# A change to a kernel

A Trainium2 kernel in raw Bass. Each change is traced through the code before it is run; then its result is given, and at the end why.

## The inputs

From the reference program:

~~~python
D_MODEL = 1024
BATCH = 1
SEQ = 128
DEPTH = 1
DEC_BATCH = 1
DEC_SEQ = 512
PAST_LEN = 128
GRID_W = 64
SSD_EXPAND = 2
SSD_D_INNER = SSD_EXPAND * D_MODEL
SSD_HEADDIM = 64
SSD_HEADS = SSD_D_INNER // SSD_HEADDIM
SSD_GROUPS = 8
D_STATE = 128
CONV_W = 5
CHUNK = 128
XBC_DIM = SSD_D_INNER + 2 * SSD_GROUPS * D_STATE
N_HEADS = 16
N_KV_HEADS = 4
HEAD_DIM = D_MODEL // N_HEADS
Q_BLOCK = 128
ROPE_THETA = 10000.0
N_KEYS = 128
N_EXPERTS = N_KEYS * N_KEYS
PEER_HEADS = 8
PEER_TOPK = 16
PEER_DQ = 256
TOK_BLOCK = 128
EPS = 1e-6
IN_SIZES = (SSD_D_INNER, XBC_DIM, SSD_HEADS, SSD_HEADS, N_HEADS * HEAD_DIM,
            N_KV_HEADS * HEAD_DIM, N_KV_HEADS * HEAD_DIM, D_MODEL, D_MODEL)
IN_DIM = SSD_D_INNER + XBC_DIM + 2 * SSD_HEADS + N_HEADS * HEAD_DIM + 2 * N_KV_HEADS * HEAD_DIM + 2 * D_MODEL
kernel_name = "hybrid_ssd_gqa_peer_diffusion_step"
~~~

The reference program's inputs, by name, type and shape:

~~~text
x_prompt: float32 [1, 128, 1024]
x_sample: float32 [1, 512, 1024]
cache_k: float32 [1, 1, 128, 4, 64]
cache_v: float32 [1, 1, 128, 4, 64]
state_ssm_fwd: float32 [1, 1, 32, 64, 128]
state_ssm_bwd: float32 [1, 1, 32, 64, 128]
c: float32 [1, 1024]
c_ctx: float32 [1024]
w_ada: float32 [1, 1024, 6144]
b_ada: float32 [1, 6144]
norm1_w: float32 [1, 1024]
norm2_w: float32 [1, 1024]
w_in: float32 [1, 1024, 9792]
conv_w: float32 [1, 5, 4096]
conv_b: float32 [1, 4096]
a_log_f: float32 [1, 32]
a_log_b: float32 [1, 32]
dt_bias_f: float32 [1, 32]
dt_bias_b: float32 [1, 32]
d_skip: float32 [1, 32]
ssd_norm_w: float32 [1, 2048]
w_ssd_out: float32 [1, 2048, 1024]
q_norm_w: float32 [1, 64]
k_norm_w: float32 [1, 64]
w_attn_out: float32 [1, 1024, 1024]
w_o: float32 [1, 1024, 1024]
w_pq: float32 [1, 1024, 2048]
peer_keys: float32 [1, 8, 2, 128, 128]
peer_u: float32 [1, 16384, 1024]
peer_v: float32 [1, 16384, 1024]
final_norm_w: float32 [1024]
~~~

## The kernel

This version passes the check below. Parts that the changes do not touch are left out, as marked.

~~~python
from contextlib import ExitStack
import concourse.bass as bass
from concourse import mybir
F32 = mybir.dt.float32
F32R = mybir.dt.float32r
U32 = mybir.dt.uint32
BF16 = mybir.dt.bfloat16
ALU = mybir.AluOpType
ACT = mybir.ActivationFunctionType
AX = mybir.AxisListType
P = 128
D = 1024
KD = D // P
T = 640
NT = T // P
TH = T // 2
EPS = 1e-6
UC = 256
HEADS, HP, NS, GROUPS = 32, 64, 128, 8
HPG = HEADS // GROUPS
DI = HEADS * HP
NH, NKV, HD = 16, 4, 64
PAST = 128
PH, TOPK, NKEYS = 8, 16, 128
SLOTS = PH * TOPK
NTS = 2
TS = NTS * P
TD = T - TS
NTD = NT - NTS
RING = 8
CW = 5
PAD = CW // 2
WC = P + PAD + 4 * P
WI = WC + 2 * PAD
N_TOK = 6
N_AT = 4
N_ZG = 16
N_SSD = 16
N_SO = 8
N_O = 4
N_PQ = 8
NPAIR = NKEYS // 2
EARLY = {n: i for i, n in enumerate(range(4, 60, 7))}
PAIR_OF = [n for n in range(NPAIR) if n not in EARLY]
PLAIN = {n: r for r, n in enumerate(PAIR_OF)}
N_PLAIN = len(PAIR_OF)
N_EXP = 2 * N_PLAIN
U_TOK = 0
U_SSD = U_TOK + N_TOK
U_AT = U_SSD + N_SSD
U_ZG = U_AT + N_AT
U_SO = U_ZG + N_ZG
# ... lines 53 to 58 stand in the diff
def group(t):
    return 0 if t == 0 else 1
class Stream:
    def __init__(self, nc, K):
        self.nc, self.K = nc, K
    def load(self, sp, n, slot):
        K = self.K
        if not (isinstance(n, int) and n < 2):
            sp.wait_ge(K.w_lo_done, n - 1)
        src = K.w_stream[bass.ds(n, 1), :, :].rearrange("o p c -> p (o c)")
        sp.dma_start(K.raw[slot][:, :], src).then_inc(K.w_loaded[slot], 16)
    def hi(self, act, n, slot, tensor_through=True):
        K = self.K
        act.wait_ge(K.w_loaded[slot], (n - slot + 2) * 8)
        if tensor_through:
            act.wait_ge(K.hilo_free, n + 1)
        self.nc.scalar.activation(K.whi[slot][:, :], K.raw[slot][:, :], ACT.Copy).then_inc(K.w_hi_done, 1)
    def lo(self, dve, n, slot):
        K = self.K
# ... lines 78 to 85 stand in the diff
    nc.tensor.matmul(out, lh, rl, start=False, stop=False)
    return nc.tensor.matmul(out, ll, rh, start=False, stop=last)
def phase_modulate(nc, K, ctx):
    S = Stream(nc, K)
    sem = K.phase_semaphores(ctx)
    sb = lambda n, s, d=F32: ctx.enter_context(nc.sbuf_tensor(n, s, d))
    qt, kt = K.QT[:, :, :].rearrange("p k t -> p (k t)"), K.KT[:, :, :].rearrange("p k t -> p (k t)")
    ada = ([K.raw[0], K.raw[1], qt[:, 0:8 * UC], qt[:, 8 * UC:16 * UC], kt[:, 0:8 * UC]]
           + [sb(f"m_ada{i}", [P, 8 * UC]) for i in range(3)])
    dtw = sb("m_dtw", [P, KD * 64])
    cT = sb("cT", [P, KD, 2])
    xT = sb("xT", [P, KD, T])
    sq = xT[:, :, :].rearrange("p k t -> p (k t)")[:, 0:D]
    ssq = sb("ssq", [P, NT])
    rstd = sb("rstd", [P, NT])
    b_col = sb("b_col", [P, 48])
    n1 = sb("n1", [P, KD])
    row = sb("m_row", [P, 2 * UC])
    modc = sb("modc", [P, 16, 2])
    with ExitStack() as x_ctx:
        xt = x_ctx.enter_context(nc.sbuf_tensor("xt", [P, NT, D], F32))
    dtwh, dtwl = sb("m_dtwh", [P, KD * 64], F32R), sb("m_dtwl", [P, KD * 64], F32R)
    dtT = K.decay[:, :, :].rearrange("p r x -> p (r x)")
    quarters = lambda bank: bank[:, :].rearrange("p (a c) -> p a c", a=4)
    ps_row, ps_col = K.bank[5], quarters(K.bank[6])
    ps_x = [[quarters(K.bank[b]) for b in pair] for pair in ((0, 1), (2, 3), (4, 7))]
    ps_dt = [K.bank[6], K.bank[7]]
    small = sem("m_small"); c_in = sem("m_c_in"); x_in = sem("m_x_in")
    ada_in = [sem(f"m_ada_in{u}") for u in range(8)]; ada_used = sem("m_ada_used"); row_zero = sem("m_row_zero")
    silu_done = sem("m_silu"); ident_done = sem("m_ident"); iota_done = sem("m_iota"); zeroed = sem("m_zeroed")
    sq_done = sem("m_sq"); ms_done = sem("m_ms"); rt_done = sem("m_rt"); rstd_done = sem("m_rstd")
    xn_done = sem("m_xn"); xT_done = sem("m_xT"); xT_ev = sem("m_xT_ev"); dt_mm = sem("m_dt_mm"); dt_ev = sem("m_dt_ev"); hf_done = sem("m_hf"); hhi_done = sem("m_hhi"); hlo_done = sem("m_hlo")
    dtw_in = sem("m_dtw_in"); dtw_hi = sem("m_dtw_hi"); dtw_lo = sem("m_dtw_lo")
    row_done = sem("m_row_done"); col_done = sem("m_col"); modc_done = sem("m_modc"); scale_done = sem("m_scale")
    block = K.block
    @block.sync
    def _(sp):
        K.enter(sp)
        sp.dma_start(cT[:, :, :], K.c_cols).then_inc(c_in, 16)
        sp.dma_start(xt[:, :, :], K.x.rearrange("(t p) d -> p t d", p=P)).then_inc(x_in, 16)
        for u in range(8):
            sp.dma_start(ada[u][:, :], K.w_ada[u]).then_inc(ada_in[u], 16)
        sp.dma_start(dtw[:, :], K.w_dt).then_inc(dtw_in, 16)
        sp.wait_ge(ada_used, 1)
        S.load(sp, 0, 0)
        S.load(sp, 1, 1)
        S.load(sp, 2, 0)
# ... lines 133 to 153 left out
    def _(act):
# ... lines 155 to 166 left out
        for t in range(NT):
            for h in range(2):
                act.wait_ge(xT_done, 2 * t + h + 1)
                nc.scalar.activation(xT[:, 4 * h:4 * h + 4, t * P:(t + 1) * P], ps_x[t % 3][h][:, :, :], ACT.Copy).then_inc(xT_ev, 1)
        act.wait_ge(ada_used, 2)
        nc.scalar.activation(row[:, :], ps_row[:, :], ACT.Copy).then_inc(row_done, 1)
        act.wait_ge(dtw_in, 16)
        act.wait_ge(xT_done, 2 * NT)
        nc.scalar.activation(dtwh[:, :], dtw[:, :], ACT.Copy).then_inc(dtw_hi, 1)
# ... lines 176 to 178 left out
        for kd in range(KD):
            for g, cols in ((group(0), slice(0, P)), (group(1), slice(P, T))):
                nc.scalar.activation(xT[:, kd, cols], xT[:, kd, cols], ACT.Identity, scale=K.mul1[:, kd, g:g + 1],
# ... lines 182 to 184 left out
        for h in range(2):
            nc.scalar.activation(dtT[0:64, h * TH:(h + 1) * TH], ps_dt[h][0:64, 0:TH], ACT.Copy).then_inc(dt_ev, 1)
        K.leave(act)
    @block.vector
    def _(dve):
# ... lines 190 to 218 left out
        S.lo(dve, 0, 0)
        for kd in range(KD):
            split(kd)
        S.lo(dve, 1, 1)
        K.leave(dve)
    K.x_turned, K.ada_taken, K.steps_split, K.steps_moved, K.lows_done = xT_done, ada_used, dtw_lo, dt_ev, hlo_done
    K.steps_mm, K.masks_made = dt_mm, iota_done
    @block.tensor
    def _(pe):
        K.enter(pe)
        pe.sem_inc(K.hilo_free, 2)
# ... lines 230 to 259 left out
        S.ready(pe, 0)
        wh, wl = (x[0][:, :].rearrange("p (k c) -> p k c", k=KD) for x in (K.whi, K.wlo))
# ... lines 262 to 273 left out
def phase_tokens(nc, K, ctx):
    S = Stream(nc, K)
    sem = K.phase_semaphores(ctx)
# ... lines 277 to 328 left out
    def _(sp):
# ... lines 330 to 358 left out
        S.load(sp, 3, 1)
        ada_load(1)
        S.load(sp, 4, 0)
        S.load(sp, 5, 1)
# ... lines 363 to 368 left out
        S.load(sp, 6, 0)
        S.load(sp, 7, 1)
        ada_load(3)
        S.load(sp, 8, 0)
# ... lines 373 to 401 left out
    def _(act):
        K.enter(act)
        def square(i, t):
# ... lines 405 to 407 left out
            if i == 2:
                nc.scalar.activation(K.vals[:, t, :], ps[t][:, n:2 * UC], ACT.Copy).then_inc(v_done, 1)
# ... lines 410 to 414 left out
        def evacuate(g):
# ... lines 416 to 423 left out
            nc.scalar.activation(out, ps_t[n % 2][:, :, :], ACT.Copy).then_inc(tr_ev, 1)
# ... lines 425 to 427 left out
        nc.scalar.activation(ex[:, :, :], ax[:, :, :], ACT.Exp, scale=-1.0).then_inc(ex_done, 1)
# ... lines 429 to 432 left out
        nc.scalar.activation(ex[:, :, :], logs[:, :, :], ACT.Exp, scale=-1.0).then_inc(inv_done, 1)
# ... lines 434 to 436 left out
        for i in range(PAIRS):
            if i == 1:
                act.wait_ge(sums_mm, 1)
                nc.scalar.activation(sums_row[:, :], ps_row[:, :], ACT.Copy).then_inc(sums_copied, 1)
# ... lines 441 to 453 left out
            if i == 0:
                act.wait_ge(ada_used, 2)
                nc.scalar.activation(row[:, :], ps_row[:, :], ACT.Copy).then_inc(row_ev, 1)
# ... lines 457 to 461 left out
            if i == 0:
                act.wait_ge(modc_done, 2)
                act.sem_inc(tr_ev, 1)
# ... lines 465 to 470 left out
    def _(dve):
# ... lines 472 to 547 left out
        S.lo(dve, 2, 0)
# ... lines 549 to 558 left out
        for i in range(PAIRS):
            for t in range(4):
                normed(i, t)
            if i < PAIRS - 1:
                S.lo(dve, 2 * i + 3, 1)
# ... lines 564 to 578 left out
            if i < PAIRS - 1:
                S.lo(dve, 2 * i + 4, 0)
# ... lines 581 to 585 left out
    def _(pe):
# ... lines 587 to 615 left out
        def first_piece():
            S.ready(pe, U_SSD)
            pe.wait_ge(x_read, NT * (PAIRS - 1) + 2)
            pe.wait_ge(v_done, 2)
            wh, wl = (x[0][:, :].rearrange("p (k c) -> p k c", k=KD)[:, :, 0:P] for x in (K.whi, K.wlo))
# ... lines 621 to 624 left out
        def unit(u):
            i, s = u // 2, u % 2
            S.ready(pe, u)
            wh, wl = (x[s][:, :].rearrange("p (k c) -> p k c", k=KD) for x in (K.whi, K.wlo))
# ... lines 629 to 679 left out
def phase_attention(nc, K, ctx):
    S = Stream(nc, K)
    sem = K.phase_semaphores(ctx)
# ... lines 683 to 718 left out
    def _(sp):
# ... lines 720 to 722 left out
        for g in range(GROUPS):
            S.load(sp, U_SSD + 2 * g + 3, 1)
            S.load(sp, U_SSD + 2 * g + 4, 0)
# ... lines 726 to 735 left out
    def _(pe):
# ... lines 737 to 776 left out
        def piece(p):
            m, half = p // 2, p % 2
            u = m // 2
            if p % 4 == 0:
                S.ready(pe, U_SSD + u)
            if half == 0 and m:
                pe.wait_ge(cin_done, m)
            wh, wl = (x[u % 2][:, :].rearrange("p (k c) -> p k c", k=KD) for x in (K.whi, K.wlo))
# ... lines 785 to 809 left out
    def _(dve):
# ... lines 811 to 850 left out
        for j in range(J + 2):
# ... lines 852 to 861 left out
            if j == 1:
                S.lo(dve, U_SSD + 1, 1)
            if j in LO_AT and j < J:
                S.lo(dve, U_SSD + LO_AT[j] + 2, LO_AT[j] % 2)
# ... lines 866 to 871 left out
        K.last_output = lambda dve: output(len(PARTS) - 1)
        K.last_convolution = last_convolution
        K.leave(dve)
    @block.scalar
    def _(act):
        K.enter(act)
        act.wait_ge(zero, 1)
        def exponentials(j, e):
# ... lines 880 to 882 left out
            ins = nc.scalar.activation(prob[j % 2][:, e, :], scores[:, e, :], ACT.Exp, bias=nb[:, j, e, 0:1], scale=SCALE,
                                       accum_out=sm[:, j, e, 0:1])
            if first(j):
                ins = nc.scalar.activation(prob0[:, e, :], scores0[:, e, :], ACT.Exp, bias=nb[:, j, e, 1:2], scale=SCALE,
                                           accum_out=sm[:, j, e, 1:2])
            ins.then_inc(exp_done, 1)
        def evacuate(j, e):
# ... lines 890 to 895 left out
            nc.scalar.activation(PT[i % 2][:, e, 0:4, at:at + P], ps_t[:, :, :], ACT.Copy)
            if first(j):
                nc.scalar.activation(PT0[:, e, :], first_turn, ACT.Copy)
            nc.scalar.activation(PT[i % 2][:, e, 4, at:at + P], last_turn, ACT.Copy).then_inc(ptev, 1)
        def conv_input(m):
            act.wait_ge(pj_mm, m + 1)
            if m % 2:
                act.sem_inc(K.hilo_free, 1)
            if m >= 2:
                act.wait_ge(conv_done, m - 1)
            nc.scalar.activation(cin[:, m % 2, PAD:PAD + P], ps_p[:, 0, 0:P], ACT.Copy)
            nc.scalar.activation(cin[:, m % 2, 2 * PAD + P:2 * PAD + TH], ps_p[:, 0, P:TH], ACT.Copy)
            nc.scalar.activation(cin[:, m % 2, 2 * PAD + TH:2 * PAD + T], ps_p[:, 1, 0:TH], ACT.Copy).then_inc(cin_done, 1)
# ... lines 909 to 924 left out
        K.last_silu = lambda act: silu(GROUPS - 1)
        K.leave(act)
    K.last_store, K.xc_out = (lambda sp: store_xc(sp, GROUPS - 1)), xc_out
    K.all_sums, K.outputs_copied = pv_done, oev
def phase_attn_out(nc, K, ctx):
    S = Stream(nc, K)
    sem = K.phase_semaphores(ctx)
# ... lines 932 to 939 left out
    def _(sp):
        K.enter(sp)
        K.last_store(sp)
        for i in range(N_AT):
            S.load(sp, U_AT + i + 3, (i + 1) % 2)
# ... lines 945 to 956 left out
    def _(pe):
        K.enter(pe)
        for i in range(N_AT):
            s = i % 2
            S.ready(pe, U_AT + i)
            if i >= 2:
                pe.wait_ge(ev_done, 4 * (i - 1))
            wh, wl = (x[s][:, :].rearrange("p (k c) -> p k c", k=KD) for x in (K.whi, K.wlo))
# ... lines 965 to 977 left out
    def _(act):
        K.enter(act)
        for q in range(4):
# ... lines 981 to 983 left out
            nc.scalar.activation(oT[0][:, 2 * q:2 * q + 2, :], K.QT[:, 2 * q:2 * q + 2, :], ACT.Copy).then_inc(oh_done, 1)
        S.hi(act, U_AT + 1, 1)
        K.last_silu(act)
        for i in range(N_AT):
# ... lines 988 to 990 left out
            for b in range(4):
                nc.scalar.activation(yb[i % 2][:, b, :], ps[i % 2][b][:, :], ACT.Copy).then_inc(ev_done, 1)
# ... lines 993 to 996 left out
    def _(dve):
# ... lines 998 to 1004 left out
        S.lo(dve, U_AT + 1, 1)
        K.last_convolution(dve)
        for i in range(N_AT - 1):
            S.lo(dve, U_AT + i + 2, i % 2)
        K.leave(dve)
    K.yb_evicted, K.yb_out = ev_done, out_done
def phase_ssd(nc, K, ctx):
    S = Stream(nc, K)
    sem = K.phase_semaphores(ctx)
# ... lines 1014 to 1074 left out
    def _(sp):
# ... lines 1076 to 1111 left out
        S.load(sp, U_ZG + 3, 1)
        for q in range(SLOTQ + 1):
# ... lines 1114 to 1119 left out
            if q >= 1:
# ... lines 1121 to 1125 left out
                for u in last_pieces(q - 1):
                    if u + 4 <= N_ZG + 2:
                        S.load(sp, U_ZG + u + 4, u % 2)
# ... lines 1129 to 1181 left out
    def _(pe):
# ... lines 1183 to 1219 left out
        def piece(u, i):
            s = u % 2
            if i == 0:
                S.ready(pe, U_ZG + u)
            wh, wl = (x[s][:, :].rearrange("p (k c) -> p k c", k=KD) for x in (K.whi, K.wlo))
# ... lines 1225 to 1267 left out
    def _(act):
        K.enter(act)
        def token_major(a):
# ... lines 1271 to 1275 left out
            nc.scalar.activation(xb[g % 2][:, c, :], ps_tr[:, :], ACT.Copy).then_inc(xb_done, 1)
        def chunk_states(a):
# ... lines 1278 to 1285 left out
            nc.scalar.activation(st[:, ORDER[k]], ps_st[:, :, :], ACT.Copy).then_inc(st_done, 1)
# ... lines 1287 to 1300 left out
        def evacuate(u, i):
            if u % 2 == 0:
# ... lines 1303 to 1309 left out
                nc.scalar.activation(z[:, i, :], ps_z[:, :], ACT.Copy).then_inc(z_copied, 1)
                if i == NT - 1:
                    act.sem_inc(K.hilo_free, 1)
                    act.wait_ge(z_copied, n + 1)
                    nc.scalar.activation(z[:, :, :], z[:, :, :], ACT.Silu).then_inc(z_silu, 1)
            elif i % 2:
# ... lines 1316 to 1319 left out
                nc.scalar.activation(gst[n % 2][:, :, :], ps_g[:, :, 0:TH], ACT.Copy).then_inc(g_copied, 1)
                if i == 3:
                    act.sem_inc(K.hilo_free, 1)
# ... lines 1323 to 1346 left out
    def _(dve):
# ... lines 1348 to 1387 left out
        for q in range(SLOTQ + 1):
            a, b, f = ssd_steps(q)
            if q == 1:
                S.lo(dve, U_ZG + 1, 1)
# ... lines 1392 to 1397 left out
            for u in last_pieces(q - 1):
                S.lo(dve, U_ZG + u + 2, u % 2)
        K.leave(dve)
def phase_ssd_out(nc, K, ctx):
    S = Stream(nc, K)
    sem = K.phase_semaphores(ctx)
# ... lines 1404 to 1408 left out
    K.merged_hi_last = sb("o_mhl", [P, 2, T], F32R)
# ... lines 1410 to 1415 left out
    K.merged_hi = sb("o_mh", [P, 6, T], F32R)
# ... lines 1417 to 1435 left out
    def _(sp):
# ... lines 1437 to 1449 left out
        S.load(sp, U_SO + 3, 1)
# ... lines 1451 to 1455 left out
        for c in range(4):
            if c:
                S.load(sp, U_SO + 2 * c + 3, 1)
            S.load(sp, U_SO + 2 * c + 4, 0)
# ... lines 1460 to 1464 left out
    def _(pe):
        K.enter(pe)
        pe.sem_inc(K.so_free, 8)
# ... lines 1468 to 1494 left out
        def weights(half):
            return [x[half][:, :].rearrange("p (k c) -> p k c", k=KD) for x in (K.whi, K.wlo)]
# ... lines 1497 to 1499 left out
        for kk in range(NK):
            half = kk // KD
            if kk % KD == 0:
                S.ready(pe, U_SO + half)
# ... lines 1504 to 1512 left out
        for c in range(1, 4):
            pe.wait_ge(K.so_free, 4 * c + 4)
            for half in range(2):
                S.ready(pe, 2 * c + (U_SO + half))
# ... lines 1517 to 1534 left out
    def _(act):
        K.enter(act)
        def high(k):
            for b in range(2):
                act.wait_ge(tr_done, 2 * k + b + 1)
                nc.scalar.activation(K.yT[0][:, k, columns(b)], tr_bank(k, b)[:, 0:width(b)], ACT.Copy, scale=wc[:, k:k + 1]).then_inc(hi_done, 1)
        def merged_high(c):
            act.wait_ge(added, c + 1)
            nc.scalar.activation(merged_high_of(c), K.merged[:, 2 * c:2 * c + 2, :], ACT.Copy).then_inc(mh, 1)
# ... lines 1544 to 1546 left out
        for t in range(NT):
            nc.scalar.activation(diag[:, t, :], K.ident[:, :], ACT.Copy, scale=ss[:, t:t + 1]).then_inc(diag_done, 1)
# ... lines 1549 to 1551 left out
        for h in range(2):
            nc.scalar.activation(rrow[:, h * TH:(h + 1) * TH], ps[1][2 + h][:, 0:TH], ACT.Copy).then_inc(row_done, 1)
# ... lines 1554 to 1572 left out
    def _(dve):
# ... lines 1574 to 1589 left out
        for k in range(NK):
            low(k)
            if k == 14:
                S.lo(dve, U_SO + 2, 0)
        for c in range(4):
            s = c % 2
            if c:
                S.lo(dve, 2 * c + (U_SO + 2), 0)
# ... lines 1598 to 1610 left out
            if c < 3:
                S.lo(dve, 2 * c + (U_SO + 3), 1)
        merged_low(3)
        S.lo(dve, U_O + 1, 1)
        K.leave(dve)
    K.all_products, K.merged_split = mm_done, ml
def phase_mix_out(nc, K, ctx):
    S = Stream(nc, K)
    sem = K.phase_semaphores(ctx)
# ... lines 1620 to 1641 left out
    def _(sp):
# ... lines 1643 to 1647 left out
        for n in range(U_O, U_PQ - 1):
            S.load(sp, n + 3, (n + 3) % 2)
        for t in range(NT):
            sp.wait_ge(res, NT + t + 1)
            sp.dma_start(K.x2_dram[t * P:(t + 1) * P, :], x[:, t, :]).then_inc(x_out, 16)
            if t == 2:
                S.load(sp, U_PQ + 2, U_PQ % 2)
# ... lines 1655 to 1665 left out
    def _(pe):
# ... lines 1667 to 1676 left out
        for n in range(U_O, U_PQ):
            i, s = (n - U_O) // 2, n % 2
            S.ready(pe, n)
            wh, wl = (w[s][:, :].rearrange("p (k c) -> p k c", k=KD) for w in (K.whi, K.wlo))
# ... lines 1681 to 1692 left out
            for t in range(NT - 1 if n == U_O else 0, NT):
# ... lines 1694 to 1699 left out
                if n == U_PQ - 1 and 2 <= t < NT - 1:
# ... lines 1701 to 1704 left out
        K.last_transposes = lambda pe: transposes(NT - 1)
        K.leave(pe)
    @block.scalar
    def _(act):
# ... lines 1709 to 1719 left out
        def root(t):
            act.wait_ge(ms_done, t + 1)
            nc.scalar.activation(ss[:, 0, t:t + 1], ss[:, 0, t:t + 1], ACT.Sqrt, scale=1.0 / D).then_inc(rt_done, 1)
        def modulated(t):
            for kd in range(KD):
                n = half(t, kd // 4)
                act.wait_ge(tr_done, n + 1)
                nc.scalar.activation(hf(t)[:, kd, :], ps_x[n % 3][:, kd % 4, :], ACT.Identity,
                                     scale=K.mul2[:, kd, group(t):group(t) + 1],
                                     bias=K.add2[:, kd, group(t):group(t) + 1]).then_inc(hf_done, 1)
        for n in range(U_O, U_PQ - 1):
# ... lines 1731 to 1750 left out
        S.hi(act, U_PQ + 1, 1)
        K.leave(act)
    @block.vector
    def _(dve):
# ... lines 1755 to 1781 left out
        for t in range(NT):
            residual(0, t)
            if t == 0:
                S.lo(dve, U_O + 2, 0)
        S.lo(dve, U_O + 3, 1)
# ... lines 1787 to 1791 left out
        S.lo(dve, U_PQ, 0)
# ... lines 1793 to 1803 left out
    K.rows_scaled, K.rows_split, K.rows_out = scaled, hl, x_out
def phase_route(nc, K, ctx):
    S = Stream(nc, K)
    sem = K.phase_semaphores(ctx)
    sb = lambda n, s, d=F32: ctx.enter_context(nc.sbuf_tensor(n, s, d))
    LOW = -3.0e38
    keys = sb("r_keys", [P, 2 * PH, NKEYS])
    q = [sb(f"r_q{i}", [P, 2, T]) for i in range(2)]
    sc = [sb(f"r_sc{i}", [P, NT, 2, NKEYS]) for i in range(2)]
    v16 = sb("r_v16", [P, NT, 2, TOPK]); i16 = sb("r_i16", [P, NT, 2, TOPK], U32); f16 = sb("r_f16", [P, NT, 2, TOPK], BF16)
    NC = 64
    cand = sb("r_cand", [P, NT, NC])
    bv = sb("r_bv", [P, NT, TOPK])
    ki = sb("r_ki", [P, 3, NT, TOPK], U32); kf = sb("r_kf", [P, 3, NT * TOPK])
    ka = sb("r_ka", [P, 3, NT * TOPK]); kp = sb("r_kp", [P, 2, NT * TOPK]); kc = sb("r_kc", [P, 2, NT, TOPK], BF16)
    name = sb("r_name", [P, 2, TOPK]); names = sb("r_names", [P, 2, TOPK, TOPK], BF16)
    eq = sb("r_eq", [P, 2, NT, TOPK, TOPK], BF16)
    fr = sb("r_fr", [P, 2, NT, TOPK, TOPK], BF16); f_done = sem("r_f_done"); fr_done = sem("r_fr_done"); bs = sb("r_bs", [P, NT, TOPK]); be = sb("r_be", [P, NT, TOPK])
    sm = sb("r_sm", [P, NT])
    slots = sb("r_slots", [P, 3, NT, SLOTS])
    PART = (slice(0, TS), slice(TS, T))
    BLOCKS = [(0, 1, 3, 8), (24, 4, 4, 4), (40, 8, 8, 1), (48, 0, 1, 16)]
    ps_S = ctx.enter_context(nc.psum_tensor("r_psS", [P, 2, TS], F32))
    ps_D = [ctx.enter_context(nc.psum_tensor(f"r_psD{m}", [P, TD], F32)) for m in range(2)]
    ps = [ps_S[:, 0, :], ps_D[0][:, :], ps_S[:, 1, :], ps_D[1][:, :]]
    ps_k = [ctx.enter_context(nc.psum_tensor(f"r_pk{i}", [P, 2, 2, NKEYS], F32)) for i in range(3)]
    ps_u = [ctx.enter_context(nc.psum_tensor(f"r_pu{m}", [P, TD], F32)) for m in range(2)]
    ps_t = ps_u[1][:, :].rearrange("p (r c) -> p r c", r=3)
    HALVES = 2 * len(EARLY)
    HELD = (1, 2, 2, 2, 2, 2, 2, 2)
    behind_queries = lambda h: range(sum(HELD[:h]), sum(HELD[:h]) + min(h, 1))
    behind_scores = lambda h: range(sum(HELD[:h]) + min(h, 1), sum(HELD[:h + 1]))
    LATE = range(sum(HELD), HALVES)
    low = K.merged_lo[:, :, :].rearrange("p k t -> p (k t)")
    uh, ul = ([low[:, (2 * r + m) * KD * P:(2 * r + m + 1) * KD * P].rearrange("p (k c) -> p k c", k=KD) for m in range(2)] for r in range(2))
    uh_done = sem("r_uh_done"); ul_done = sem("r_ul_done")
    ur = [sb(f"r_ur{m}", [P, KD, P]) for m in range(2)]
    ua = [sb(f"r_ua{m}", [P, TD]) for m in range(2)]
    u_in = [sem("r_u_in0"), sem("r_u_in1")]; u_mm = sem("r_u_mm"); u_ev = sem("r_u_ev"); a_out = [sem("r_a_out0"), sem("r_a_out1")]
    k_in = sem("r_k_in"); mm_done = sem("r_mm"); q_done = sem("r_q_done"); sc_mm = sem("r_sc_mm"); sc_done = sem("r_sc_done")
    x_eq = sem("r_x_eq"); x_mul = sem("r_x_mul"); x_sum = sem("r_x_sum"); x_done = sem("r_x_done")
    LOOKED_UP = PH - 1; named = sem("r_named")
    chain = sem("r_chain"); top_done = sem("r_top"); sub_done = sem("r_sub"); be_done = sem("r_be_done"); slot_done = sem("r_slot")
    tr_done = sem("r_tr"); ev_done = sem("r_ev")
    def load_early(queue, i):
        queue.dma_start(ur[i % 2][:, :, :].rearrange("p k c -> p (k c)"), K.u_early[i // 2, i % 2]).then_inc(u_in[i % 2], 16)
    block = K.block
    @block.sync
    def _(sp):
        K.enter(sp)
# ... lines 1854 to 1861 stand in the diff
        K.enter(pool)
        def early_lo(i):
            m = i % 2
            pool.wait_ge(uh_done, i + 1)
# ... lines 1866 to 1877 stand in the diff
            nc.gpsimd.tensor_tensor(found, found, fr[:, :, :, :, :].rearrange("p c t e k -> p (c t) (e k)"), ALU.mult).then_inc(x_mul, 1)
            pool.wait_ge(x_mul, h + 1)
            for i, n in enumerate((8 * TOPK, 4 * TOPK, 2 * TOPK)):
                nc.gpsimd.tensor_tensor(found[:, :, 0:n], found[:, :, 0:n], found[:, :, n:2 * n], ALU.add).then_inc(x_sum, 1)
                pool.wait_ge(x_sum, 3 * h + i + 1)
            pair = found.rearrange("p (c t) n -> p c t n", c=2)
# ... lines 1884 to 1896 stand in the diff
            def product(m, sides):
                cols = slice(m * P, (m + 1) * P)
                for k in range(KD):
                    for lhs, r, first, last in ((wh, 0, k == 0, False), (wh, 1, False, False), (wl, 0, False, k == KD - 1)):
                        for side in sides:
                            mm = nc.tensor.matmul(ps[2 * m + side], lhs[:, k, cols], (K.h2S, K.h2D)[side][r][:, k, :], start=first, stop=last)
                return mm
            if h == 0:
                pe.wait_ge(K.rows_scaled, NT + 1)
                pe.wait_ge(K.rows_split, NTS)
                product(0, (0,))
                K.last_transposes(pe)
                product(1, (0,))
                pe.wait_ge(K.rows_scaled, 2 * NT)
                pe.wait_ge(K.rows_split, NT)
            for m in range(2):
                mm = product(m, (0, 1) if h else (1,))
            mm.then_inc(mm_done, 1)
        def scores(h, s):
            pe.wait_ge(q_done, 4 * h + 4)
            if not (isinstance(h, int) and h == 0):
                pe.wait_ge(sc_done, 3 * h)
            for t in range(NT):
                for c in range(2):
                    mm = nc.tensor.matmul(ps_k[t // 2][:, t % 2, c, :], q[s][:, c, t * P:(t + 1) * P],
                                          keys[:, bass.ds(2 * h + c, 1), :].rearrange("p o k -> p (o k)"), start=True, stop=True)
            mm.then_inc(sc_mm, 1)
        def early_hidden(i):
            m = i % 2
            pe.wait_ge(ul_done, i + 1)
            if i >= 2:
                pe.wait_ge(u_ev, i - 1)
            for k in range(KD):
                mm = mm3(nc, ps_u[m][:, :], (uh[m][:, k, :], ul[m][:, k, :]), (K.h2D[0][:, k, :], K.h2D[1][:, k, :]), k == 0, k == KD - 1)
            mm.then_inc(u_mm, 1)
        for h in range(PH):
            queries(h, h % 2)
            for i in behind_queries(h):
                early_hidden(i)
            if h == 0:
                pe.wait_ge(k_in, 16)
            scores(h, h % 2)
            for i in behind_scores(h):
                early_hidden(i)
# ... lines 1941 to 1943 left out
        pe.wait_ge(slot_done, PH)
        pe.wait_ge(u_ev, HALVES)
# ... lines 1946 to 1953 left out
    def _(act):
        K.enter(act)
        def copies(h, s):
            act.wait_ge(mm_done, h + 1)
            act.sem_inc(K.hilo_free, 1)
            if not (isinstance(h, int) and h < 2):
                act.wait_ge(sc_mm, h - 1)
            for m in range(2):
                for a in range(2):
                    nc.scalar.activation(q[s][:, m, PART[a]], ps[2 * m + a], ACT.Copy).then_inc(q_done, 1)
        def score_copies(h, s):
            act.wait_ge(sc_mm, h + 1)
            if not (isinstance(h, int) and h < 2):
                act.wait_ge(top_done, h - 1)
            for b in range(3):
                n = 2 if b < 2 else 1
                nc.scalar.activation(sc[s][:, 2 * b:2 * b + n, :, :], ps_k[b][:, 0:n, :, :], ACT.Copy).then_inc(sc_done, 1)
        def replicas(h):
            act.wait_ge(f_done, h + 1)
            if h:
                act.wait_ge(x_mul, h)
            for c in range(2):
                nc.scalar.activation(fr[:, c, :, :, :], f16[:, :, c, :].unsqueeze(3).to_broadcast([P, NT, TOPK, TOPK]), ACT.Copy).then_inc(fr_done, 1)
        def gate_exp(h):
            act.wait_ge(sub_done, h + 1)
            nc.scalar.activation(be[:, :, :], bs[:, :, :], ACT.Exp).then_inc(be_done, 1)
        def early_hi(i):
            m = i % 2
            act.wait_ge(u_in[m], 16 * (i // 2 + 1))
            if i >= 2:
                act.wait_ge(u_mm, i - 1)
            nc.scalar.activation(uh[m], ur[m][:, :, :], ACT.Copy).then_inc(uh_done, 1)
        def early_gelu(i):
            m = i % 2
            act.wait_ge(u_mm, i + 1)
            if i + 2 < HALVES:
                act.wait_ge(ul_done, i + 1)
                load_early(act, i + 2)
            if i >= 2:
                act.wait_ge(a_out[m], 16 * (i // 2))
            nc.scalar.activation(ua[m][:, :], ps_u[m][:, :], ACT.Gelu_apprx_tanh).then_inc(u_ev, 1)
            act.wait_ge(u_ev, i + 1)
            act.dma_start(K.a_dram[i // 2, m], ua[m][:, :]).then_inc(a_out[m], 16)
        act.wait_ge(K.rows_out, 16 * NT)
        early_hi(0)
        early_hi(1)
        for h in range(PH):
            copies(h, h % 2)
            for i in behind_queries(h):
                early_gelu(i)
                if i + 2 < HALVES:
# ... lines 2005 to 2010 stand in the diff
                    early_hi(i + 2)
            if h:
                replicas(h - 1)
                gate_exp(h - 1)
        for i in LATE:
            early_gelu(i)
        replicas(PH - 1)
        gate_exp(PH - 1)
        for m in range(2):
            act.wait_ge(a_out[m], 16 * len(EARLY))
        for t in range(NTD):
            act.wait_ge(tr_done, t + 1)
            nc.scalar.activation(K.slotsT[:, :, t * P:(t + 1) * P], ps_t[:, :, :], ACT.Copy).then_inc(ev_done, 1)
        K.leave(act)
    @block.vector
    def _(dve):
        K.enter(dve)
        done = [0]
        def stage(instructions):
            for ins in instructions:
                done[0] += 1
                ins.then_inc(chain, 1)
            dve.wait_ge(chain, done[0])
        def top16(rows):
            stage(nc.vector.max(best[:, 0:8], values) for values, best, _ in rows)
            stage(nc.vector.max_index(index[:, 0:8], best[:, 0:8], values) for values, best, index in rows)
            stage(nc.vector.match_replace(out=values, in_to_replace=best[:, 0:8], in_values=values, imm_value=LOW)
                  for values, best, _ in rows)
            stage(nc.vector.max(best[:, 8:16], values) for values, best, _ in rows)
            stage(nc.vector.max_index(index[:, 8:16], best[:, 8:16], values) for values, best, index in rows)
        def search(h, s):
            dve.wait_ge(sc_done, 3 * h + 3)
            top16([(sc[s][:, t, c, :], v16[:, t, c, :], i16[:, t, c, :]) for t in range(NT) for c in range(2)])
            for at, a0, na, nb in BLOCKS:
                ins = nc.vector.tensor_tensor(cand[:, :, at:at + na * nb].rearrange("p t (a b) -> p t a b", a=na),
                                              v16[:, :, 0, a0:a0 + na].unsqueeze(3).to_broadcast([P, NT, na, nb]),
                                              v16[:, :, 1, 0:nb].unsqueeze(2).to_broadcast([P, NT, na, nb]), ALU.add)
            ins.then_inc(top_done, 1)
            if h:
# ... lines 2050 to 2056 stand in the diff
            stage([nc.vector.tensor_scalar(ki[:, 0], ki[:, 2], 3, None, ALU.logical_shift_right),
                   nc.vector.tensor_scalar(ki[:, 1], ki[:, 2], 2, None, ALU.logical_shift_right)])
            stage([nc.vector.tensor_copy(kf[:, :, :], ki[:, :, :, :].rearrange("p c t k -> p c (t k)"))])
            stage([nc.vector.tensor_scalar(ka[:, 0], kf[:, 0], 3.0, None, ALU.min),
                   nc.vector.tensor_scalar(ka[:, 1], kf[:, 1], 10.0, 6.0, ALU.min, ALU.max),
                   nc.vector.tensor_scalar(ka[:, 2], kf[:, 2], 48.0, 40.0, ALU.min, ALU.max)])
            stage([nc.vector.tensor_tensor(kp[:, 0], ka[:, 1], ka[:, 2], ALU.add),
                   nc.vector.scalar_tensor_tensor(kp[:, 1], ka[:, 1], 4.0, ka[:, 2], ALU.mult, ALU.add)])
            kcf = kc[:, :, :, :].rearrange("p c t k -> p c (t k)")
            stage([nc.vector.tensor_tensor(kcf[:, 0], kp[:, 0], ka[:, 0], ALU.add),
                   nc.vector.scalar_tensor_tensor(kp[:, 1], ka[:, 0], 8.0, kp[:, 1], ALU.mult, ALU.add)])
            stage([nc.vector.tensor_tensor(kcf[:, 1], kp[:, 1], kf[:, 2], ALU.subtract)])
            if h == 0:
                dve.wait_ge(named, 1)
            if h:
                dve.wait_ge(x_done, h)
            for c in range(2):
                nc.vector.tensor_tensor(eq[:, c, :, :, :], kc[:, c, :, :].unsqueeze(2).to_broadcast([P, NT, TOPK, TOPK]),
                                        names[:, c, :, :].unsqueeze(1).to_broadcast([P, NT, TOPK, TOPK]), ALU.is_equal).then_inc(x_eq, 1)
        def look_up(h):
            slot = slice(TOPK * h, TOPK * (h + 1))
            dve.wait_ge(x_eq, 2 * h + 2)
            dve.wait_ge(fr_done, 2 * h + 2)
            found = eq[:, :, :, :, :].rearrange("p c t e k -> p (c t) (e k)")
            stage([nc.vector.tensor_tensor(found, found, fr[:, :, :, :, :].rearrange("p c t e k -> p (c t) (e k)"), ALU.mult)])
            for n in (8 * TOPK, 4 * TOPK, 2 * TOPK):
                stage([nc.vector.tensor_tensor(found[:, :, 0:n], found[:, :, 0:n], found[:, :, n:2 * n], ALU.add)])
            pair = found.rearrange("p (c t) n -> p c t n", c=2)
            stage([nc.vector.tensor_tensor(slots[:, 0:2, :, slot], pair[:, :, :, 0:TOPK], pair[:, :, :, TOPK:2 * TOPK], ALU.add)])
        def weights(h):
            slot = slice(TOPK * h, TOPK * (h + 1))
            dve.wait_ge(be_done, h + 1)
            stage([nc.vector.tensor_reduce(sm[:, :], be[:, :, :], axis=AX.X, op=ALU.add)])
            stage([nc.vector.reciprocal(sm[:, :], sm[:, :])])
            nc.vector.tensor_tensor(slots[:, 2, :, slot], be[:, :, :], sm[:, :].unsqueeze(2).to_broadcast([P, NT, TOPK]),
                                    ALU.mult).then_inc(slot_done, 1)
            dve.wait_ge(slot_done, h + 1)
        S.lo(dve, U_PQ + 1, 1)
        dve.wait_ge(K.rows_out, 16 * NT)
        stage([nc.vector.tensor_copy(name[:, 0, 0:1], K.iota[:, 61:62]),
               nc.vector.tensor_copy(name[:, 0, 1:TOPK], K.iota[:, 46:61]),
               nc.vector.tensor_scalar(name[:, 1, :], K.iota[:, 0:TOPK], -1.0, 64.0, ALU.mult, ALU.add)])
        nc.vector.tensor_copy(names[:, :, :, :], name[:, :, :].unsqueeze(3).to_broadcast([P, 2, TOPK, TOPK])).then_inc(named, 1)
        for h in range(PH):
            search(h, h % 2)
        look_up(PH - 1)
        weights(PH - 1)
# ... lines 2104 to 2107 left out
def phase_gates(nc, K, ctx):
    sem = K.phase_semaphores(ctx)
# ... lines 2110 to 2124 left out
    K.ae_in = sem("p_ae_in"); K.ve_in = [sem("p_ve_in0"), sem("p_ve_in1")]
    K.gate_products, K.gates_copied, K.rows_copied, K.last_gates = mm_done, ev_done, row_done, stage[(BLOCKS - 1) % 2]
    block = K.block
    @block.sync
    def _(sp):
        K.enter(sp)
        sp.dma_start(K.hidden_early[:, :, :], K.a_dram[0].rearrange("m j t -> j m t")).then_inc(K.ae_in, 16)
        sp.wait_ge(K.w_lo_done, U_EXP + 2)
        sp.dma_start(K.raw[1][:, :], K.w_stream[U_EXP + 3]).then_inc(K.w_loaded[1], 16)
# ... lines 2134 to 2190 left out
    def _(act):
        K.enter(act)
        nc.scalar.activation(identr[:, :], K.ident[:, :], ACT.Copy).then_inc(id_done, 1)
        for g in range(ALL):
            if g < NTS:
                act.wait_ge(row_mm, g + 1)
                for i in range(2):
                    nc.scalar.activation(K.hrow[:, g, i * 512:(i + 1) * 512].rearrange("p (k c) -> p k c", k=4), ps_h[i][:, :, :], ACT.Copy).then_inc(row_done, 1)
# ... lines 2199 to 2201 left out
            for h in range(2):
                act.wait_ge(mm_done, 2 * g + h + 1)
                at = Q * i + Q // 2 * h
                nc.scalar.activation(stage[b % 2][:, :, at:at + Q // 2].rearrange("p i t -> p t i"),
                                     ps[g % 2][h][:, :, :], ACT.Copy).then_inc(ev_done, 1)
        K.leave(act)
def phase_experts(nc, K, ctx):
    sem = K.phase_semaphores(ctx)
# ... lines 2210 to 2216 left out
    FIRST = [sum(COUNT[:r]) for r in range(R)]
# ... lines 2218 to 2229 left out
    gate2 = K.raw[0][:, 0:D]
    norm_w = K.raw[1][:, 0:D]
# ... lines 2232 to 2252 left out
    def _(sp):
        K.enter(sp)
        def load(unit):
            slot = slot_of(unit)
            sp.wait_ge(K.w_lo_done, unit - 1)
            sp.dma_start(K.raw[slot][:, :], K.w_stream[unit]).then_inc(K.w_loaded[slot], 16)
# ... lines 2259 to 2280 left out
        for r in range(R):
            n = PAIR_OF[r]
            if r == 0:
                load(U_EXP + 4)
# ... lines 2285 to 2290 left out
            if 1 <= r and 2 * r + 3 < 2 * R:
                load(U_EXP + 2 * r + 3)
            if r and 2 * r + 4 < 2 * R:
                load(U_EXP + 2 * r + 4)
# ... lines 2295 to 2308 left out
        sp.wait_ge(K.w_lo_done, U_EXP + 2 * R - 1)
        sp.dma_start(gate2, K.gates[1:2, D:2 * D].partition_broadcast(P).rearrange("p o d -> p (o d)")).then_inc(gate_in, 16)
        sp.wait_ge(K.w_lo_done, U_EXP + 2 * R)
# ... lines 2312 to 2338 left out
    def _(pe):
        K.enter(pe)
        def hidden(r):
            slot = slot_of(u_unit(r))
            pe.wait_ge(K.w_lo_done, u_unit(r) + 1)
            wh, wl = (x[slot][:, :].rearrange("p (k c) -> p k c", k=KD) for x in (K.whi, K.wlo))
# ... lines 2345 to 2353 left out
        def output(r):
            s, slot = r % 2, slot_of(v_unit(r))
            pe.wait_ge(K.w_lo_done, v_unit(r) + 1)
# ... lines 2357 to 2360 left out
            vh, vl = (x[slot][:, :].rearrange("p (c d) -> p c d", c=2) for x in (K.whi, K.wlo))
# ... lines 2362 to 2389 left out
    def _(act):
        K.enter(act)
        def split_hi(unit):
            slot = slot_of(unit)
            act.wait_ge(K.w_loaded[slot], (unit - slot + 2) * 8)
            nc.scalar.activation(K.whi[slot][:, :], K.raw[slot][:, :], ACT.Copy).then_inc(K.w_hi_done, 1)
# ... lines 2396 to 2401 left out
        def w_hi(r):
# ... lines 2403 to 2405 left out
            nc.scalar.activation(Wh[r % 2][:, :, :], A[:, :, :], ACT.Copy).then_inc(wh_done, 1)
# ... lines 2407 to 2438 left out
    def _(dve):
# ... lines 2440 to 2443 left out
        def split_lo(unit):
            slot = slot_of(unit)
            dve.wait_ge(K.w_hi_done, unit + 1)
            nc.vector.tensor_tensor(K.wlo[slot][:, :], K.raw[slot][:, :], K.whi[slot][:, :].bitcast(F32),
                                    ALU.subtract).then_inc(K.w_lo_done, 1)
# ... lines 2449 to 2549 left out
                dve.wait_ge(y_mm, R)
            if 1 <= t < NT:
                residual(t)
            if 1 <= t <= NT:
                mean_square(t - 1)
            if t >= 2:
                norm(t - 2)
        K.leave(dve)
def run_phase(nc, K, phase, begins=True, ends=True):
    if begins:
        K.new_ctx, K.new_sems, K.phases_left = ExitStack(), [], K.phases_run
        K.phases_run += 1
    phases_left, sem_ctx, sems = K.phases_left, K.new_ctx, K.new_sems
    def phase_semaphores(ctx):
        def sem(name):
            sems.append(sem_ctx.enter_context(nc.semaphore(name)))
            return sems[-1]
        return sem
    def clear_previous(pool):
        if begins:
            for s in K.previous_sems:
                pool.sem_clear(s)
    def enter(engine):
        if begins and phases_left:
            engine.wait_ge(K.left, 5 * phases_left)
    def leave(engine):
        if ends:
            engine.drain().then_inc(K.left, 1)
    K.phase_semaphores, K.clear_previous, K.enter, K.leave = phase_semaphores, clear_previous, enter, leave
    with ExitStack() as ctx:
        phase(nc, K, ctx)
    if ends:
        K.previous_ctx.close()
        K.previous_ctx, K.previous_sems = K.new_ctx, K.new_sems
def build(nc, K):
    ctx = ExitStack()
    with ctx:
        sb = lambda n, s, d=F32: ctx.enter_context(nc.sbuf_tensor(n, s, d))
        sem = lambda n: ctx.enter_context(nc.semaphore(n))
        K.raw = [sb(f"w_raw{i}", [P, 8 * UC]) for i in range(2)]
        K.whi = [sb(f"w_hi{i}", [P, 8 * UC], F32R) for i in range(2)]
        K.wlo = [sb(f"w_lo{i}", [P, 8 * UC], F32R) for i in range(2)]
        K.w_loaded = [sem("w_loaded0"), sem("w_loaded1")]
        K.previous_ctx, K.previous_sems = ExitStack(), []
# ... lines 2594 to 2599 stand in the diff
        K.silu_c = sb("silu_c", [P, KD, 2])
        K.ssq = sb("ssd_ssq", [P, NT, GROUPS])
        K.dt, K.offsets = sb("dt", [P, NT, 64]), sb("offsets", [P, 2, NT * HEADS])
        K.decay = sb("decay", [P, 6, NT * HEADS])
        with ExitStack() as h_ctx:
            K.hT = [h_ctx.enter_context(nc.sbuf_tensor(f"hT{i}", [P, KD, T], F32R)) for i in range(2)]
            with ExitStack() as o:
                K.QT = o.enter_context(nc.sbuf_tensor("QT", [P, KD, T], F32))
                with ExitStack() as kv:
                    K.KT = kv.enter_context(nc.sbuf_tensor("KT", [P, NKV, T + PAST], F32))
                    K.vals = kv.enter_context(nc.sbuf_tensor("vals", [P, NT + 1, NKV * HD], F32))
                    K.pieces = kv.enter_context(nc.psum_tensor("c_pp", [P, 2, 512], F32))
                    with ExitStack() as banks:
                        K.bank = [K.pieces[:, 0, :], K.pieces[:, 1, :]]
                        K.bank += [banks.enter_context(nc.psum_tensor(f"t_bank{i}", [P, 2 * UC], F32)) for i in range(2, 8)]
                        run_phase(nc, K, phase_modulate, ends=False)
                        run_phase(nc, K, phase_tokens, begins=False)
                    run_phase(nc, K, phase_attention, ends=False)
                run_phase(nc, K, phase_attn_out, begins=False)
            run_phase(nc, K, phase_ssd)
        K.so_free = sem("so_free")
        with ExitStack() as m:
            K.merged = m.enter_context(nc.sbuf_tensor("merged", [P, KD, T], F32))
        K.merged_lo = sb("merged_lo", [P, KD, T], F32R)
        with ExitStack() as yc:
            K.yT = [yc.enter_context(nc.sbuf_tensor(f"yT{i}", [P, DI // P, T], F32R)) for i in range(2)]
            run_phase(nc, K, phase_ssd_out, ends=False)
        K.h2D = [sb(f"h2D{i}", [P, KD, TD], F32R) for i in range(2)]
        flat = K.merged[:, :, :].rearrange("p k t -> p (k t)")
        K.hrow, K.ysum = (flat[:, i * NTS * D:(i + 1) * NTS * D].rearrange("p (t d) -> p t d", t=NTS) for i in range(2))
        K.sidx, K.sgate = (flat[:, 4 * D + i * NTS * SLOTS:4 * D + (i + 1) * NTS * SLOTS].bitcast(d).rearrange("p (t s) -> p t s", t=NTS)
                           for i, d in enumerate((U32, F32)))
        K.g_out = [sem("g_out0"), sem("g_out1")]
        K.gathered = [sem(f"gathered{b}") for b in range(RING)]
        with ExitStack() as s:
            v_at = nc.sbuf_base
            K.h2S = [s.enter_context(nc.sbuf_tensor(f"h2S{i}", [P, KD, TS], F32R)) for i in range(2)]
            K.h32 = s.enter_context(nc.sbuf_tensor("h32", [P, KD, TD], F32))
            run_phase(nc, K, phase_mix_out, begins=False, ends=False)
            K.slotsT = s.enter_context(nc.sbuf_tensor("slotsT", [P, 3, TD], F32))
            K.v_rows_early = [nc.alloc_sbuf_tensor_at(f"p_ve{i}", [P, 2, D], F32, offset=v_at + i * 8 * D) for i in range(2)]
            K.hidden_early = nc.alloc_sbuf_tensor_at("p_ae", [P, 2, TD], F32, offset=nc.sbuf_base + 9 * 4 * P + 16 * 4 * D)
            run_phase(nc, K, phase_route, begins=False)
            run_phase(nc, K, phase_gates, ends=False)
        run_phase(nc, K, phase_experts, begins=False)
# ... lines 2645 to 2648 left out
def kernel(**inputs):
# ... lines 2650 to 2673 left out
    arrays = {
# ... lines 2675 to 2679 left out
        "w_stream": stream, "u_early": u_early, "v_early": v_early,
# ... lines 2681 to 2695 left out
    K = Shared()
# ... lines 2697 to 2704 left out
        setattr(K, name, nc.dram_tensor(name, shape, F32, kind="Internal").ap())
# ... lines 2706 to 2711 left out
~~~

## The check

Each version is built for the chip and then run in the instruction-level simulator with its race detector on. The run must end, and the outputs must be finite and agree with the reference within bounds. A version can fail by a data race, a semaphore race, a deadlock, NaN or inf, wrong values, a read of memory that it has not written, or a refusal by the build. The simulator fills memory that was never written with NaN and refuses most reads of bytes that still belong to an earlier tile.

## Change 1, to the kernel above

~~~diff
--- before.py
+++ after.py
@@ -53,6 +53,7 @@
 U_O = U_SO + N_SO
 U_PQ = U_O + N_O
 U_EXP = U_PQ + N_PQ
+U_ADDED = U_PQ + 2
 N_UNITS = U_EXP + N_EXP
 class Shared:
     pass
@@ -78,8 +79,18 @@
         dve.wait_ge(K.w_hi_done, n + 1)
         self.nc.vector.tensor_tensor(K.wlo[slot][:, :], K.raw[slot][:, :], K.whi[slot][:, :].bitcast(F32),
                                      ALU.subtract).then_inc(K.w_lo_done, 1)
+    def minus_hi(self, act, n, slot):
+        K = self.K
+        act.wait_ge(K.w_hi_done, n + 1)
+        self.nc.scalar.activation(K.wlo[slot][:, :], K.whi[slot][:, :].bitcast(F32), ACT.Copy, scale=-1.0).then_inc(K.w_minus_done, 1)
+    def add_raw(self, pool, n, slot):
+        K = self.K
+        pool.wait_ge(K.w_minus_done, n - U_ADDED + 1)
+        self.nc.gpsimd.dma_start(K.wlo[slot][:, :], K.w_stream[n], accum_op=ALU.add).then_inc(K.w_added, 16)
     def ready(self, pe, n):
         pe.wait_ge(self.K.w_lo_done, n + 1)
+    def ready_added(self, pe, n):
+        pe.wait_ge(self.K.w_added, 16 * (n - U_ADDED + 1))
 def mm3(nc, out, lhs, rhs, first, last):
     (lh, ll), (rh, rl) = lhs, rhs
     nc.tensor.matmul(out, lh, rh, start=first, stop=False)
@@ -1854,8 +1865,10 @@
         sp.dma_start(keys[:, :, :], K.keys_t).then_inc(k_in, 16)
         for i in range(2):
             load_early(sp, i)
-        for n in range(U_PQ + 3, U_PQ + 3 + PH):
-            S.load(sp, n, n % 2)
+        S.load(sp, U_PQ + 3, (U_PQ + 3) % 2)
+        for n in range(U_PQ + 4, U_PQ + 3 + PH):
+            sp.wait_ge(K.w_hi_done, n - 1)
+            sp.dma_start(K.raw[n % 2][:, :], K.w_stream[n]).then_inc(K.w_loaded[n % 2], 16)
         K.leave(sp)
     @block.gpsimd
     def _(pool):
@@ -1866,12 +1879,19 @@
             if i >= 2:
                 pool.wait_ge(u_mm, i - 1)
             nc.gpsimd.tensor_tensor(ul[m], ur[m][:, :, :], uh[m].bitcast(F32), ALU.subtract).then_inc(ul_done, 1)
-        made = lambda h: sum(HELD[:h + 1]) + 2
-        for i in range(made(0)):
+        for i in range(2):
             early_lo(i)
+        def lows(h):
+            for i in behind_queries(h):
+                if i + 2 < HALVES:
+                    early_lo(i + 2)
+            S.add_raw(pool, h + (U_PQ + 2), h % 2)
+            for i in behind_scores(h):
+                if i + 2 < HALVES:
+                    early_lo(i + 2)
+        lows(0)
         for h in range(LOOKED_UP):
-            for i in range(made(h), min(made(h + 1), HALVES)):
-                early_lo(i)
+            lows(h + 1)
             pool.wait_ge(x_eq, 2 * h + 2)
             pool.wait_ge(fr_done, 2 * h + 2)
             found = eq[:, :, :, :, :].rearrange("p c t e k -> p (c t) (e k)")
@@ -1884,13 +1904,18 @@
             nc.gpsimd.tensor_tensor(slots[:, 0:2, :, TOPK * h:TOPK * (h + 1)], pair[:, :, :, 0:TOPK], pair[:, :, :, TOPK:2 * TOPK],
                                     ALU.add).then_inc(x_done, 1)
             pool.wait_ge(x_done, h + 1)
+        pool.wait_ge(K.w_added, 16 * PH)
+        pool.sem_inc(K.w_lo_done, PH)
         K.clear_previous(pool)
         K.leave(pool)
     @block.tensor
     def _(pe):
         K.enter(pe)
         def queries(h, s):
-            S.ready(pe, h + U_PQ)
+            if h < 2:
+                S.ready(pe, h + U_PQ)
+            else:
+                S.ready_added(pe, h + U_PQ)
             if not (isinstance(h, int) and h == 0):
                 pe.wait_ge(q_done, 4 * h)
             wh, wl = (w[s][:, :].rearrange("p (k c) -> p k c", k=KD) for w in (K.whi, K.wlo))
@@ -2005,6 +2030,7 @@
                     early_hi(i + 2)
             score_copies(h, h % 2)
             S.hi(act, h + (U_PQ + 2), h % 2)
+            S.minus_hi(act, h + (U_PQ + 2), h % 2)
             for i in behind_scores(h):
                 early_gelu(i)
                 if i + 2 < HALVES:
@@ -2050,7 +2076,6 @@
                 weights(h - 1)
                 dve.wait_ge(fr_done, 2 * h)
             nc.vector.tensor_copy(f16[:, :, :, :], i16[:, :, :, :]).then_inc(f_done, 1)
-            S.lo(dve, h + U_PQ + 2, h % 2)
             dve.wait_ge(top_done, h + 1)
             top16([(cand[:, t], bv[:, t, :], ki[:, 2, t, :]) for t in range(NT)])
             nc.vector.tensor_tensor(bs[:, :, :], bv[:, :, :], bv[:, :, 0:1].to_broadcast([P, NT, TOPK]), ALU.subtract).then_inc(sub_done, 1)
@@ -2594,6 +2619,7 @@
         K.left, K.phases_run = sem("phases_left"), 0
         K.block = ctx.enter_context(nc.Block())
         K.w_hi_done, K.w_lo_done, K.hilo_free = (sem(n) for n in ("w_hi_done", "w_lo_done", "hilo_free"))
+        K.w_minus_done, K.w_added = sem("w_minus_done"), sem("w_added")
         K.ident, K.ones, K.iota = sb("ident", [P, P]), sb("ones", [P, P]), sb("iota", [P, P])
         K.tri_le, K.tri_gt, K.tri_ge, K.tri_lt = (sb(n, [P, P]) for n in ("tri_le", "tri_gt", "tri_ge", "tri_lt"))
         K.mul1, K.add1, K.mul2, K.add2 = (sb(n, [P, KD, 2]) for n in ("mul1", "add1", "mul2", "add2"))
~~~

### Trace

1. Hunks in order.
 - Constants: `U_ADDED = U_PQ + 2`. With `U_SSD`=6, `U_AT`=22, `U_ZG`=26, `U_SO`=42, `U_O`=50, `U_PQ`=54 and `U_EXP`=62, it is 56.
 - `Stream`: adds `minus_hi` (ACT, `whi` to `wlo`, increments `w_minus_done`), `add_raw` (accumulating DMA from Pool, `w_stream[n]` into `wlo`, increments `w_added` by 16) and `ready_added` (PE waits on `w_added`).
 - Route, SP: unit 57 keeps `S.load`; units 58 to 64 wait on `w_hi_done` instead of `w_lo_done`.
 - Route, Pool: `early_lo` calls move into `lows(h)`, each with one `add_raw`. At the end come a wait for `w_added` 128 and `sem_inc(K.w_lo_done, PH)`.
 - Route, PE: `queries` for h of 2 and more uses `ready_added`.
 - Route, ACT: `S.minus_hi` after `S.hi`. Route, DVE: `S.lo` removed.
 - `build`: semaphores `w_minus_done` and `w_added`.

2. Raw slots. Does the earlier refill overwrite a tile still being read? For n=58, SP waits `w_hi_done` >= 57, reached by `hi` of unit 56, which reads `raw[0]`. No `lo` reads `raw` for units 56 to 63 any more, since `add_raw` reads DRAM. A middle trip, n=61, waits for 60, which is `hi` of unit 59. The last, n=64, waits for 63, which is `hi` of unit 62. Unit 57 waits for `w_lo_done` 56, which DVE's `S.lo(dve, U_PQ + 1, 1)` supplies. The load counts stay one completed load per slot: `hi` of 56 waits for `(56-0+2)*8` = 464 = 29 loads, units 0, 2, ..., 56. Closed by `sp.wait_ge(K.w_hi_done, n - 1)`.

3. Writing `wlo` from ACT. Does `minus_hi(56)` overwrite unit 54's low part while PE reads it? `S.hi` of 56 waits for `hilo_free` 57, which `copies(0)` completes after `mm_done` 1, so the products with `wlo[0]` have finished. `minus_hi` then waits for `w_hi_done` 57 before reading `whi[0]`, so the read-after-write on ACT itself is covered too. PE and ACT both only read `whi[0]` afterwards. Negating a value already rounded to float32r loses nothing. Closed.

4. The operand of the DMA. It is issued by `nc.gpsimd`. The Trainium skill's page on DMA puts both accumulation and casting on the software path, and says that a float32r destination always casts. Source `w_stream[n]` is [128, 2048], and so is `wlo`. Whether the builder takes accumulation and a cast to float32r together is not shown. Arithmetically, -hi + raw equals the old raw - hi. Pool waits for `w_minus_done` >= n-55, hence 1 for unit 56, so the destination holds -hi when the accumulate starts. This leaves a small build risk and no value fault.

5. Pool order and deadlock. `HELD` sums to 15 and `HALVES` is 16. `early_lo(0)` and `early_lo(1)` come first.
 - `lows(0)`: `behind_queries(0)` is empty; add 56; then i=0 gives `early_lo(2)`. ACT makes `early_hi(2)` after `minus_hi(56)`, in the same order.
 - `lows(1)`: i=1 gives `early_lo(3)`, then add 57, then i=2 gives `early_lo(4)`.
 - `lows(7)`: i=13 gives `early_lo(15)`, add 63, and i=14 gives none. All 16 low parts are made.
 Pool's look-up of head 0 follows `lows(1)`, which needs ACT through `minus_hi(57)`. ACT reaches that without `x_mul`, because `replicas(0)` comes later and has no `x_mul` wait at h=0. At ACT trip 2, `replicas(1)` waits for `x_mul` 1, after Pool has passed `lows(1)`. At trip 3, `score_copies(3)` needs `top_done` 2, which `search(1)` gives before its wait for `x_done`. PE `queries(2)` needs only adds that Pool issued before its look-up waits. No cycle is found.

6. The end counts. `w_lo_done` stands at 56 after unit 55. Pool adds 8, giving 64, and the gates phase waits for `U_EXP + 2` = 64 before loading unit 65. The waits at 56 (SP for unit 57, PE for unit 55) have been passed before Pool's increment, since `w_added` 128 depends on `hi` of 63 and hence on `mm_done` 8. The final wait for 128 is the total of eight DMAs, so it has no ambiguity.

7. The intermediate waits on `w_added`. Can two of these DMAs be in flight together? PE at h=2 runs `pe.wait_ge(self.K.w_added, 16 * (n - U_ADDED + 1))` with n=56, so it waits for 16. The DMA for unit 57 increments the same semaphore. Its issue needs:
 - `pool.wait_ge(K.w_minus_done, 2)`;
 - behind that, `hi` of 57, which waits for `hilo_free` 58;
 - behind that, `copies(1)` on `mm_done` 2, from `queries(1)`, whose weights are unit 55.
 None of this waits for the DMA of unit 56, because unit 56 is first read in `queries(2)`.

8. Does something on Pool hold it instead? Between `add_raw(56)` and `add_raw(57)` Pool runs `early_lo(2)` and `early_lo(3)`, with waits on `uh_done`, `u_mm` and its own `tensor_tensor` work. None waits on `w_added`; the only such wait on Pool is the one for 128 at the end. Program order on Pool orders the issue of these two DMAs, not their increments of `w_added`. The Trainium skill's DMA page states that two DMAs through one queue are not ordered in completion, that each posts its increments engine by engine, and that with two in flight on one semaphore a wait for a multiple of 16 can pass before the earlier has landed. So 16 may be made up of, say, 12 increments from unit 56 and 4 from unit 57.

9. Same question for later trips. Unit 58's issue needs `copies(2)`, hence `queries(2)`, hence `w_added` 16, a count that fixes neither DMA as complete. `queries(3)` waits for 32 while DMA 58 may be in flight: issuing 58 needs `queries(2)`, not `queries(3)`. `queries(7)` waits for 96 with unit 62's DMA possibly in flight. Every intermediate wait, 16 to 96, has the successor unordered against it. Others of the kernel's streams with intermediate waits use one semaphore per slot, such as `w_loaded[slot]`, `u_in[m]` and `a_out[m]`; `w_added` serves both slots. The suspicion stands.

10. Consequence. If 16 is met by a mixture, PE reads `wlo[0]` while rows are still being accumulated, which would also be a data race. The semaphore ambiguity comes first, on the increments themselves, and does not depend on which bytes are late.

11. DVE after the removal. The `S.lo` that went carried a wait on `w_hi_done`. The neighbours `f16` copy and `top16` have their own waits, `dve.wait_ge(top_done, h + 1)` and `chain`, so nothing else leaned on it.

12. Weighing. Slots, ordering of `wlo` writes, counts at the phase end and the waits' progress all close. The fault is the shared `w_added`, met at PE's wait for 16 in `queries(2)` with DMA 57 unordered against it. Lesser risks are a build refusal of the accumulating float32r DMA, or a simulator that treats one Pool queue as completing in order. The forecast is that the race detector reports a semaphore race on `w_added`.

Verdict before the run: it fails with a semaphore race (chance of passing: 22 in 100).

### Result

The version failed with a semaphore race.

~~~text
SemaphoreRace: Pool (I-13900) increments semaphore 107:w_added from 16 to 32 and is not ordered after PE (I-14349)'s wait for it >= 16, which can be met by Pool (I-13892) (incremented it to 16) and also by this update: on hardware the wait may pass after either.
~~~

## Trying a fix

Steps 7 to 9 found it: Pool I-13892 is `add_raw(56)`, reaching 16; I-13900 is `add_raw(57)`, reaching 32; PE I-14349 is the wait for 16 in `queries(2)`. A repair must give each `wlo` slot its own count of `w_added`.

~~~diff
--- before.py
+++ after.py
@@ -87,9 +87,9 @@
         K = self.K
         pool.wait_ge(K.w_minus_done, n - U_ADDED + 1)
-        self.nc.gpsimd.dma_start(K.wlo[slot][:, :], K.w_stream[n], accum_op=ALU.add).then_inc(K.w_added, 16)
+        self.nc.gpsimd.dma_start(K.wlo[slot][:, :], K.w_stream[n], accum_op=ALU.add).then_inc(K.w_added[slot], 16)
     def ready(self, pe, n):
         pe.wait_ge(self.K.w_lo_done, n + 1)
     def ready_added(self, pe, n):
-        pe.wait_ge(self.K.w_added, 16 * (n - U_ADDED + 1))
+        pe.wait_ge(self.K.w_added[n % 2], 16 * ((n - U_ADDED) // 2 + 1))
 def mm3(nc, out, lhs, rhs, first, last):
     (lh, ll), (rh, rl) = lhs, rhs
@@ -1905,5 +1905,6 @@
                                     ALU.add).then_inc(x_done, 1)
             pool.wait_ge(x_done, h + 1)
-        pool.wait_ge(K.w_added, 16 * PH)
+        for added in K.w_added:
+            pool.wait_ge(added, 8 * PH)
         pool.sem_inc(K.w_lo_done, PH)
         K.clear_previous(pool)
@@ -2620,5 +2621,5 @@
         K.block = ctx.enter_context(nc.Block())
         K.w_hi_done, K.w_lo_done, K.hilo_free = (sem(n) for n in ("w_hi_done", "w_lo_done", "hilo_free"))
-        K.w_minus_done, K.w_added = sem("w_minus_done"), sem("w_added")
+        K.w_minus_done, K.w_added = sem("w_minus_done"), [sem("w_added0"), sem("w_added1")]
         K.ident, K.ones, K.iota = sb("ident", [P, P]), sb("ones", [P, P]), sb("iota", [P, P])
         K.tri_le, K.tri_gt, K.tri_ge, K.tri_lt = (sb(n, [P, P]) for n in ("tri_le", "tri_gt", "tri_ge", "tri_lt"))
~~~

The next add to a slot, unit n+2, needs `hi` of n+2, hence `mm_done` of the queries that read unit n, hence PE's wait on that slot. Its increment is therefore ordered after the wait. PE waits for 16, 32 and 48 per slot, and Pool for 64 on both, four adds each. One more semaphore is taken. A hidden fault, such as the values of the accumulating float32r DMA, is the remaining risk, and a modest one. Chance of passing: 85 in 100.

The patched version passed the check.

The run confirms that the split counts build, end and give values within bounds, the accumulating float32r DMA included; the patched version was not run on a chip. The patch cures the fault. Separate counts are not the only repair, as "must" before the run has it: a wait on Pool for the full count of one add before it issues the next would also order the increments, at the price of the overlap. The patch adds no wait between units 56 and 57, so their DMAs may still be in flight together, and it gives up no part of the change; it costs one more semaphore. No run tested the end waits for 64 alone.

## Why change 1 failed

The rule, for DMAs that each add 16 to one semaphore: an increment that a wait did not count is safe only if it is ordered after the wait, or after the increments that the wait counted. The Trainium skill's page on DMA asks for one semaphore per in-flight slot.

Before the change, `S.lo` on DVE raised `w_lo_done` by one per unit, each after the last in one engine's order, so PE's `n + 1` had one meaning.

A chip would be at risk too (not run): each DMA posts 16 single increments, so a mixture from units 56 and 57 can reach 16 while `wlo[0]` still holds negated high parts in places. The page reports stale reads of this kind on trn2.

The trace in hindsight. The forecast before the first run was right; steps 7 and 8 decided it and hold. Recounted, 29 loads give 464, units 56 to 61 give 96, and the end count is 56 + 8 = 64. Step 9's comparison with the kernel's other streams rests partly on left-out lines.

Step 4's doubt about the build was settled by the failing version, which was built and run; the patched version settles its values. The patched version also keeps the slot refills, the Pool order and the final `sem_inc`, which supports steps 2, 5 and 6 in the simulator. The late read of step 10 goes with the split.

To carry over. When several DMAs raise one semaphore, as when a DMA replaces a compute instruction that fed a two-slot buffer, check for each intermediate wait whether the next DMA can be issued before that wait has passed and before the DMAs that it counts have completed. If it can, give each slot its own semaphore and recount the thresholds per slot, or make the issuing engine wait for the earlier DMA's full count first.
